# A change to a kernel

A Trainium2 kernel in Tile. Each change is traced through the code before it is run; then its result is given, and at the end why.

## The inputs

From the reference program:

~~~python
D_MODEL = 1024
BATCH = 1
SEQ = 1024
DEPTH = 1
CHUNK = 64
Q_BLOCK = 128
MIX_WIDTH = D_MODEL
GLA_WIDTH = MIX_WIDTH // 2
DSA_WIDTH = MIX_WIDTH - GLA_WIDTH
GLA_HEADS = 4
GLA_DV = GLA_WIDTH // GLA_HEADS
GLA_DK = GLA_DV // 2
GLA_QK = GLA_HEADS * GLA_DK
GLA_LOWRANK = 16
GLA_TAU = 16.0
DSA_HEADS = 8
DSA_DH = DSA_WIDTH // DSA_HEADS
IDX_HEADS = 8
IDX_DIM = 64
TOPK_MAX = 256
D_FF = 2816
LN_EPS = 1e-5
RMS_EPS = 1e-6
DEEPNORM_ALPHA = (2.0 * DEPTH) ** 0.25
DEEPNORM_BETA = (8.0 * DEPTH) ** -0.25
IN_SPLITS = (GLA_QK, GLA_QK, GLA_WIDTH, GLA_WIDTH, GLA_LOWRANK,
             DSA_WIDTH, DSA_WIDTH, DSA_WIDTH, IDX_HEADS * IDX_DIM, IDX_DIM, IDX_HEADS)
IN_TOTAL = 2 * GLA_QK + 2 * GLA_WIDTH + GLA_LOWRANK + 3 * DSA_WIDTH + IDX_HEADS * IDX_DIM + IDX_DIM + IDX_HEADS
kernel_name = "hymba_gla_dsa_macaron_deepnorm"
_drawn_inputs = setup_inputs
def setup_inputs(seed: int = 0) -> dict:
    key = jax.random.key(seed)
    ks = jax.random.split(key, 17)
    nrm = lambda k, shape, fan_in, gain=1.0: jax.random.normal(k, shape, jnp.float32) * (gain * fan_in ** -0.5)
    return {
        "x": jax.random.normal(ks[0], (BATCH, SEQ, D_MODEL), jnp.float32),
        "w_in": nrm(ks[1], (DEPTH, D_MODEL, IN_TOTAL), D_MODEL),
        "w_gla_a2": nrm(ks[2], (DEPTH, GLA_LOWRANK, GLA_QK), GLA_LOWRANK),
        "b_gla_a": 0.1 * jax.random.normal(ks[3], (DEPTH, GLA_QK), jnp.float32),
        "gla_norm_g": 1.0 + 0.02 * jax.random.normal(ks[4], (DEPTH, GLA_DV), jnp.float32),
        "w_out": nrm(ks[5], (DEPTH, MIX_WIDTH, D_MODEL), MIX_WIDTH, DEEPNORM_BETA),
        "ffn1_w_gu": nrm(ks[6], (DEPTH, D_MODEL, 2 * D_FF), D_MODEL),
        "ffn1_w_down": nrm(ks[7], (DEPTH, D_FF, D_MODEL), D_FF, DEEPNORM_BETA),
        "ffn2_w_gu": nrm(ks[8], (DEPTH, D_MODEL, 2 * D_FF), D_MODEL),
        "ffn2_w_down": nrm(ks[9], (DEPTH, D_FF, D_MODEL), D_FF, DEEPNORM_BETA),
        "ln1_g": 1.0 + 0.02 * jax.random.normal(ks[10], (DEPTH, D_MODEL), jnp.float32),
        "ln1_b": 0.02 * jax.random.normal(ks[11], (DEPTH, D_MODEL), jnp.float32),
        "ln2_g": 1.0 + 0.02 * jax.random.normal(ks[12], (DEPTH, D_MODEL), jnp.float32),
        "ln2_b": 0.02 * jax.random.normal(ks[13], (DEPTH, D_MODEL), jnp.float32),
        "ln3_g": 1.0 + 0.02 * jax.random.normal(ks[14], (DEPTH, D_MODEL), jnp.float32),
        "ln3_b": 0.02 * jax.random.normal(ks[15], (DEPTH, D_MODEL), jnp.float32),
    }
def setup_inputs(seed=0):
    import zlib
    import numpy as np
    out = dict(_drawn_inputs(seed))
    spreads = {}
    factors = {'b_gla_a': 6.666,
     'gla_norm_g': 24.136,
     'ln2_g': 2.863,
     'ln2_b': 2.716,
     'ln3_g': 8.246,
     'ln3_b': 8.229}
    for name, (base, spread) in spreads.items():
        noise = np.random.default_rng([zlib.crc32(name.encode()), seed]).standard_normal(out[name].shape)
        drawn = base * np.exp(spread * noise) if base else spread * noise
        out[name] = __import__('jax').numpy.asarray(drawn.astype(out[name].dtype))
    for name, factor in factors.items():
        out[name] = (out[name] * factor).astype(out[name].dtype)
    return out
~~~

## The kernel

This version passes the check below. Parts that the changes do not touch are left out, as marked.

~~~python
from contextlib import ExitStack, contextmanager
import concourse.bass as bass
import concourse.tile as tile
from concourse import mybir
from concourse.masks import make_identity
F32 = mybir.dt.float32
F32R = mybir.dt.float32r
BF16 = mybir.dt.bfloat16
F16 = mybir.dt.float16
I32 = mybir.dt.int32
U8 = mybir.dt.uint8
AF = mybir.ActivationFunctionType
ALU = mybir.AluOpType
PSUM = bass.MemoryType.PSUM
DRAM = bass.MemoryType.DRAM
P = 128
T = 1024
D = 1024
KD = D // P
FF = 2816
NF = FF // P
NB = T // P
HT = T // 2
HP = P // 2
TOPK = 256
ALPHA = 2.0**0.25
LN_EPS = 1e-5
RMS_EPS = 1e-6
NEG = -3.0e38
DROP = -(2.0**100)
RING = 6
# ... lines 32 to 37 stand in the diff
        self.pool = pool
        self.descs = []
        self.made = []
        self.spare = ()
        self.more = None
        self.turn = 0
    def add(self, view, loads, clear=False):
        self.descs.append((view, loads, clear))
        return len(self.descs) - 1
    def need(self, first, last, ring=RING):
        top = min(first + ring - 1, len(self.descs) - 1)
        assert last <= top
        while len(self.made) <= top:
            self._make(len(self.made))
    def _make(self, i):
        nc = self.nc
        view, loads, clear = self.descs[i]
        raw = self.raw(f"raw{i}")
        hi, lo = self.pair(i)
        if clear:
            nc.gpsimd.memset(raw, 0.0)
        for dst, src in loads:
            nc.sync.dma_start(dst(view(raw)), src)
        nc.scalar.activation(hi, raw, AF.Copy)
        if i in self.spare:
            for c in range(0, 1024, 256):
                nc.gpsimd.tensor_sub(lo[:, c : c + 256], raw[:, c : c + 256], hi[:, c : c + 256])
        else:
            nc.vector.tensor_sub(lo, raw, hi)
        self.made.append((view(hi), view(lo)))
    def get(self, i):
        return self.made[i]
    def raw(self, name):
        self.turn += 1
        pool = self.more if self.more and self.turn % 2 else self.pool
        return pool.tile([P, 1024], F32, tag="raw", name=name, bufs=2)
    def pair(self, name):
        return [
            self.pool.tile([P, 1024], F32R, tag=t, name=f"{t}{name}", bufs=RING) for t in ("whi", "wlo")
        ]
    def split(self, dst, src):
        hi, lo = dst
        self.nc.scalar.activation(hi, src, AF.Copy)
        self.nc.vector.tensor_sub(lo, src, hi)
def v_cols(t):
    return t.rearrange("p (k f) -> p k f", k=KD)
def v_rows(t):
    return t.rearrange("p (k f) -> p k f", k=2)
def v_flat(t):
    return t
def whole(v):
    return v
class Block:
    def __init__(self, ctx, tc, aps):
        self.ctx = ctx
        self.tc = tc
        self.nc = tc.nc
        self.a = aps
        nc = self.nc
        E = ctx.enter_context
        self.const = E(tc.tile_pool(name="const", bufs=1))
        self.small = E(tc.tile_pool(name="small", bufs=3))
        self.dram = E(tc.tile_pool(name="dram", bufs=1, space=DRAM))
        self.wpool = E(tc.tile_pool(name="wpool", bufs=1))
        edge = E(tc.tile_pool(name="edge", bufs=1, side="right"))
        edge.tile([P, 96], U8, name="edge")
        self.ps_pj = E(tc.tile_pool(name="ps_pj", bufs=2, space=PSUM))
        self.ps_tp = E(tc.tile_pool(name="ps_tp", bufs=2, space=PSUM))
        self.ident = self.const.tile([P, P], F32, name="ident")
        make_identity(nc, self.ident)
        self.neghalf = self.const.tile([P, 4], F32, name="neghalf")
        nc.gpsimd.memset(self.neghalf, -0.5)
# ... lines 110 to 116 left out
        self.turn = 0
# ... lines 118 to 120 left out
    def in_order(self, *engines):
        body = self.nc.cur_bb.bb.instructions
        last = body[-1]
        yield
        body = self.nc.cur_bb.bb.instructions
        start = next(k for k in reversed(range(len(body))) if body[k] is last) + 1
        prev = {}
        for i in body[start:]:
            if i.engine in (engines or (mybir.EngineType.PE,)) and i.name not in self.loose:
                if i.engine in prev:
                    self.tc.add_manual_dep(
                        i,
                        prev[i.engine].name,
                        mybir.DependencyInfo(mybir.DependencyClass.NoSync, mybir.DependencyReason.DATA),
                        reason="in_order",
                    )
                prev[i.engine] = i
    @contextmanager
    def any_order(self):
        last = self.nc.cur_bb.bb.instructions[-1]
        yield
        body = self.nc.cur_bb.bb.instructions
        start = next(k for k in reversed(range(len(body))) if body[k] is last) + 1
        self.loose.update(i.name for i in body[start:])
    @contextmanager
    def behind(self, first, engine):
        last = self.nc.cur_bb.bb.instructions[-1]
        yield
        body = self.nc.cur_bb.bb.instructions
        start = next(k for k in reversed(range(len(body))) if body[k] is last) + 1
        i = next(i for i in body[start:] if i.engine == engine)
        assert first.engine == engine
        self.tc.add_manual_dep(
            i,
            first.name,
            mybir.DependencyInfo(mybir.DependencyClass.NoSync, mybir.DependencyReason.DATA),
            reason="behind",
        )
# ... lines 159 to 168 left out
    def split_T(self, src, b, xT, k0=0, k1=KD, bank=None):
# ... lines 170 to 172 left out
        for g in range(k0, k1, 4):
            pool, tag, n = bank or (self.ps_tp, "tp", 2)
            pt = pool.tile([P, 4, P], F32, tag=tag, name=self.uid("tp"), bufs=n)
            for j in range(4):
                nc.tensor.transpose(pt[:, j, :], src[:, (g + j) * P : (g + j + 1) * P], self.ident)
# ... lines 178 to 187 left out
    def rsqrt(self, dst, src, n):
        self.nc.gpsimd.tensor_tensor(dst, src, self.neghalf[:, :n], ALU.pow)
    def bcast_row(self, pool, src, name):
        t = pool.tile([P, D], F32, tag=name, name=self.uid(name), bufs=1)
        self.tc.keep_in_program_order(self.nc.sync.dma_start(t, src.to_broadcast([P, D])))
# ... lines 193 to 202 left out
    def layer_norm(self, t, g_bc, b_bc, st, scale=1.0):
# ... lines 204 to 211 left out
        for c in range(2):
            cs = slice(c * 512, (c + 1) * 512)
            nc.vector.scalar_tensor_tensor(t[:, cs], t[:, cs], rs, b_bc[:, cs], ALU.mult, ALU.add)
    DOWN = (("A11", "11"), ("A12", "21"), ("S2", "T2"), ("S4", "22"), ("S1", "T1"), ("S3", "T3"), ("A22", "T4"))
    def two_sums(self, hl, first, second):
        for i, name in enumerate((first, second)):
            self.sums[name] = [t[:, 4 * i : 4 * i + 4, :] for t in hl]
    def turn_in(self, src, j, name):
        pt = self.ps_tp.tile([P, 4, P], F32, tag="tp", name=self.uid("tp"))
        for k in range(4):
            self.nc.tensor.transpose(pt[:, k, :], src[:, k * P : (k + 1) * P], self.ident)
        g, b = self.affine
        for k in range(4):
            r = 4 * (int(name[0]) - 1) + k
            self.nc.scalar.activation(
                src[:, k * P : (k + 1) * P], pt[:, k, :], AF.Identity, bias=b[:, r : r + 1], scale=g[:, r : r + 1]
            )
        self.split_turned(src, j, name)
    def split_turned(self, src, j, name):
        dst = [t[:, :, j * P : (j + 1) * P] for t in self.sums[name]]
        self.w.split(dst, src.rearrange("p (k t) -> p k t", k=4))
    def split_in(self, src, j, name):
        self.w.split([t[:, j, :] for t in self.sums[name]], src)
# ... lines 235 to 251 left out
    def plain_weights(self, r, between=None):
        out = {}
        for k, t in enumerate(r, 1):
            hl = [q.rearrange("p (k f) -> p k f", k=4) for q in self.w.pair(self.uid("q"))]
            if between:
                for j in range(4):
                    self.w.split([q[:, j, :] for q in hl], t[:, j, :])
                    between(4 * k - 4 + j)
            else:
                self.w.split(hl, t)
# ... lines 262 to 264 left out
    def quad_weights(self, r, out):
        G = self.nc.gpsimd
        a11, a21, a12, a22 = [t[:, :, f * P : (f + 1) * P] for t in r for f in range(2)]
        for srcs in ((("A11", a11), ("A12", a12)), (("A22", a22),)):
            hl = [t.rearrange("p (s k f) -> p s k f", s=2, k=4) for t in self.w.pair(self.uid("q"))]
            for i, (name, src) in enumerate(srcs):
                out[name] = [t[:, i] for t in hl]
                self.w.split(out[name], src)
# ... lines 273 to 277 left out
        for names, t in ((("S4", "S1"), r[1]), (("S2", "S3"), r[0])):
# ... lines 279 to 281 left out
            self.w.split(hl, t)
# ... lines 283 to 295 left out
    def bank(self, ps):
        pool, tag, n = ((ps, "y", 2), (ps, "z", 2), (self.ps_pj, "pj", 2))[self.turn % 3]
        self.turn += 1
# ... lines 299 to 332 left out
    def gate_up(self, w_gu, first, fills, ps, cp, h_dram, w_down, t_dram):
# ... lines 334 to 338 left out
            self.fill = list(items)
        def quad(g, i):
            a = {}
            w = self.quad_weights(self.quad_raw(w_gu, i * FF + 2 * g * P), a)
            next(w)
            return self.quad(a, w, ps, cp)
        def store(g, h, spare):
            a11, a12, a21, a22 = h
            s1, s2, s4 = spare
            V.tensor_add(s1, a12, a22)
            V.tensor_sub(s2, s1, a11)
            V.tensor_sub(a12, a11, a12)
            V.tensor_sub(s4, a21, s2)
            left = {"A11": a11, "A12": a21, "A22": a22, "S1": s1, "S2": s2, "S3": a12, "S4": s4}
            for m, (name, _) in enumerate(self.DOWN):
                nc.sync.dma_start(h_dram[g][m], left[name])
            for i in range(g - 2 if g < 6 else g - 1, g if g > 4 else g - 1):
                if i >= 0:
                    self.down_sums(w_down, t_dram, i)
        fill(fills[0])
        h = {}
        for c in "12":
            for i, a in enumerate(first):
                banks = [self.bank(ps) for _ in range(2)]
                for k in "12":
                    for j in range(4):
                        for f in range(2):
                            ends = [(k, j) == ("1", 0), (k, j) == ("2", 3)]
                            self.step_of(banks[f], a[f"A{f + 1}{k}"], k + c, j, *ends)
                for f in range(2):
                    if i == 0:
                        t = h[f, c] = self.c_tile(cp, "c")
                        nc.scalar.activation(t, banks[f], AF.Silu)
                    else:
                        V.tensor_mul(h[f, c], h[f, c], banks[f])
        fill(fills[1])
        begun = quad(1, 0)
        next(begun)
        assert not self.fill
        yield
        store(0, [h[f, c] for f in range(2) for c in "12"], [self.c_tile(cp, "s") for _ in range(3)])
        for g in range(1, NF // 2):
            prods = []
            for i in range(2):
                prods.append(list(begun or quad(g, i))[-1])
                begun = None
                if i == 0:
                    for t in prods[0]:
                        nc.scalar.activation(t, t, AF.Silu)
            for t, q in zip(*prods):
                V.tensor_mul(t, t, q)
            store(g, prods[0], prods[1][:3])
        self.down_sums(w_down, t_dram, NF // 2 - 1)
    def down_sums(self, w_down, t_dram, i):
        nc = self.nc
        G = nc.gpsimd
        r = []
        for j in range(2):
            t = self.w.raw(self.uid("rt"))
            f = 2 * i + j
            nc.sync.dma_start(t, w_down[f * P : (f + 1) * P, :])
            r.append(t)
        (b11, b12), (b21, b22) = [(t[:, :512], t[:, 512:]) for t in r]
        G.tensor_sub(b11, b12, b11)
        G.tensor_sub(b12, b22, b12)
        G.tensor_sub(b22, b22, b11)
        G.tensor_sub(b21, b21, b22)
        for j in range(2):
            nc.sync.dma_start(t_dram[i][j], r[j])
    def down(self, w_down, h_dram, t_dram, ps, load, after_block, after_all=None, ordered=None, room=None):
        nc = self.nc
        V = nc.vector
# ... lines 411 to 417 stand in the diff
            if name[0] == "T":
                j, c = {"T1": (0, 0), "T3": (0, 1), "T4": (1, 0), "T2": (1, 1)}[name]
                right = t_dram[i][j]
            else:
                j, c = [int(k) - 1 for k in name]
                f = 2 * i + j
                right = w_down[f * P : (f + 1) * P, :]
            if pool:
                hl = [pool.tile([P, 1024], F32R, tag=k, name=self.uid(k), bufs=more) for k in ("dhi", "dlo")]
                t = hl[1].bitcast(F32)
            else:
                t = self.w.raw(self.uid("rd"))
            nc.sync.dma_start(t[:, :HT], h_dram[i][m])
            nc.sync.dma_start(t[:, HT:], right[:, c * 512 : (c + 1) * 512])
# ... lines 432 to 437 stand in the diff
                made.append(prepare(*divmod(len(made), ng)))
# ... lines 439 to 447 stand in the diff
            lh, ll = [x[:, r * P : (r + 1) * P] for x in hl]
            wh, wl = [x[:, HT:][:, cols] for x in hl]
            bank = bank[:, cols]
            for n, (left, right) in enumerate(((lh, wh), (lh, wl), (ll, wh))):
                nc.tensor.matmul(bank, left, right, start=(i == 0 and n == 0), stop=(i == ng - 1 and n == 2))
        def res(c, y):
            V.scalar_tensor_tensor(c, c, 2.0 * ALPHA, y, ALU.mult, ALU.add)
        def inc(c, y):
            V.tensor_add(c, c, y)
        def stat(b, c):
            V.bn_stats(stats[b][:, c, :], acc[b][:, c * 512 : (c + 1) * 512])
        def finish(name, r, p):
            a1, a2 = [acc[r][:, c * 512 : (c + 1) * 512] for c in range(2)]
            b1, b2 = [acc[4 + r][:, c * 512 : (c + 1) * 512] for c in range(2)]
            if name == "A11":
                nc.scalar.activation(u[r], p, AF.Copy)
            elif name == "A12":
                res(a1, p)
            elif name == "S2":
                inc(u[r], p)
            elif name == "S4":
                res(a2, p)
            elif name == "S1":
                inc(a2, p)
                res(b2, p)
            elif name == "S3":
                inc(b2, p)
                res(b1, p)
            elif name == "A22":
                if room and r == 3:
                    for h, c in enumerate(halves):
                        if h:
                            p = self.ps_pj.tile([P, 512], F32, tag="pj", name=self.uid("pd"), bufs=2)
                        add_all(p, c)
                        inc(b1[:, c], p[:, c])
                        V.bn_stats(quarters[:, h, :], b1[:, c])
                    after_block(4 + r, acc, quarters)
                    return
                inc(b1, p)
                rest.append(lambda: (stat(4 + r, 0), after_block(4 + r, acc, stats[4 + r])))
                if not ordered:
                    rest.pop()()
        def follow(name, r):
            a1, a2 = [acc[r][:, c * 512 : (c + 1) * 512] for c in range(2)]
            b1, b2 = [acc[4 + r][:, c * 512 : (c + 1) * 512] for c in range(2)]
            if name == "A12":
                inc(a1, u[r])
                stat(r, 0)
            elif name == "S4":
                inc(a2, u[r])
            elif name == "S1":
                inc(b2, u[r])
                stat(r, 1)
                after_block(r, acc, stats[r])
            elif name == "S3":
                inc(b1, u[r])
                if room and r == 3:
                    for h, c in enumerate(halves):
                        V.bn_stats(quarters[:, 2 + h, :], b2[:, c])
                else:
                    stat(4 + r, 1)
        tail = more or 3
        halves = [slice(c, c + 256) for c in (0, 256)]
        quarters = self.small.tile([P, 4, 6], F32, tag="st4", name=self.uid("st4"), bufs=1) if room else None
        turns = [(b, k) for b in range(4) for k in (0, 4)] if after_all else []
        stats = [self.stats[:, b] for b in range(NB)]
        rest = []
        acc = None
        for m, (name, _) in enumerate(self.DOWN):
            pools = ((self.ps_tp, "tp"), (self.ps_pj, "pj")) if m % 2 else ((ps, "z"), (ps, "y"))
            out = [pool.tile([P, 512], F32, tag=t, name=self.uid("pd"), bufs=2) for pool, t in pools for _ in range(2)]
            ends = range(ng - (tail if m == last else 2), ng)
            pinned = ExitStack()
            if m == last and ordered:
                ordered.enter_context(self.in_order())
                pinned.enter_context(self.in_order(mybir.EngineType.Activation, mybir.EngineType.DVE))
            def add_all(bank, cols):
                for i in range(ng):
                    add(bank, 3, last, i, cols)
            if m == last and room:
                pinned.enter_context(self.in_order())
            for turn, grp in enumerate((range(0, 2), *([i] for i in range(2, ends[0])), ends)):
                upto(m * ng + grp[-1] + 3)
                if m in (3, 4) and turn % 2 == 0:
                    ahead()
                if grp is ends:
                    while turns and m == last:
                        after_all(*turns.pop(0), acc)
                    if not room:
                        pinned.close()
                for r in range(4):
                    for i in grp:
                        if not (room and m == last and r == 3):
                            add(out[r], r, m, i)
                    if grp is ends:
                        finish(name, r, out[r])
                if m == last and turns:
# ... lines 545 to 551 stand in the diff
                follow(name, r)
        return rest, acc
    def mixer_units(self, w_in, w_out):
        add = self.w.add
        def cols(c0):
            return w_in[:, c0 : c0 + P].rearrange("(k p) f -> p k f", p=P)
        u = {}
        u["m"] = add(
            v_cols,
            [
                (lambda v: v[:, :, 0 : C_END - C_IK], w_in[:, C_IK:C_END].rearrange("(k p) f -> p k f", p=P)),
                (lambda v: v[:, :, R_GA : R_GA + 16], w_in[:, C_GA : C_GA + 16].rearrange("(k p) f -> p k f", p=P)),
            ],
            clear=True,
        )
        u["iq"] = [add(v_cols, [(whole, cols(C_IQ + t * P))]) for t in range(4)]
        def gla_units(p):
            u["gq", p] = add(v_cols, [(whole, cols(C_GQ + p * P))])
            u["gk", p] = add(v_cols, [(whole, cols(C_GK + p * P))])
            grp = []
            for j in range(4):
                rows = w_in[j * 256 : (j + 1) * 256, :]
                grp.append(
                    add(
                        v_rows,
                        [
                            (
                                lambda v, o=o: v[:, :, o : o + 256],
                                rows[:, c + p * 256 : c + p * 256 + 256].rearrange("(k p) f -> p k f", p=P),
                            )
                            for o, c in ((0, C_GV), (256, C_GG))
                        ],
                    )
                )
            u["gvg", p] = grp[0]
        u["dk"] = [add(v_cols, [(whole, cols(C_DK + t * P))]) for t in range(4)]
        gla_units(0)
        grp = []
        for j in range(4):
            rows = w_in[j * 256 : (j + 1) * 256, C_DV : C_DV + 512]
            grp.append(add(v_rows, [(whole, rows.rearrange("(k p) f -> p k f", p=P))]))
        u["dv"] = grp[0]
        gla_units(1)
        u["dq"] = [add(v_cols, [(whole, cols(C_DQ + t * P))]) for t in range(4)]
        u["out"] = []
        for c in range(2):
            first = None
            for j in range(4):
                i = add(
                    v_rows,
                    [
                        (
                            whole,
                            w_out[j * 256 : (j + 1) * 256, c * 512 : (c + 1) * 512].rearrange(
                                "(k p) f -> p k f", p=P
                            ),
                        )
                    ],
                )
                first = i if first is None else first
            u["out"].append(first)
        return u
    def proj_feat(self, u, i, xT, m=P):
        return list(self.proj_steps(u, i, xT, m))[-1]
    def proj_steps(self, u, i, xT, m=P):
        nc = self.nc
        xh, xl = xT[0][i], xT[1][i]
        wh, wl = self.w.get(u)
        pt = self.unit_bank("pf")
        for k in range(KD):
            nc.tensor.matmul(pt[:m], wh[:, k, :m], xh[:, k, :], start=(k == 0), stop=False)
            nc.tensor.matmul(pt[:m], wh[:, k, :m], xl[:, k, :], start=False, stop=False)
# ... lines 624 to 630 left out
    def tok_steps(self, u, b, xT):
# ... lines 632 to 635 left out
        for k in range(KD):
            wh, wl = self.w.get(u + k // 2)
# ... lines 638 to 641 left out
    def index_parts(self, u, xT, ip, mT, between, later):
# ... lines 643 to 647 left out
        for i in range(2):
# ... lines 649 to 658 left out
            next(between, None)
            for t in range(4):
# ... lines 661 to 667 left out
                next(between, None)
# ... lines 669 to 683 left out
    def index_scores(self, b, parts, wI, ip, sp, ps, scores):
# ... lines 685 to 687 left out
        sc = scores[b] = sp.tile([P, n], F32, name=f"score{b}")
# ... lines 689 to 707 left out
    def search_keys(self, scores, keep, sp, tp):
        nc = self.nc
        V = nc.vector
        turn = sp.tile([P, 32], I32, name="turn")
        for i in range(31):
            nc.gpsimd.memset(turn[:, i : i + 1], (1 << i) | (1 << i >> 1))
        nc.gpsimd.memset(turn[:, 31:32], 1 << 30)
        V.tensor_scalar(turn[:, 31:32], turn[:, 31:32], -1, None, ALU.bitwise_xor)
        state = []
        for gi, grp in enumerate(((2, 3, 4, 5), (6,), (7,))):
            s = {"blocks": grp, "act": gi >= 1, "id": gi, "n": (grp[-1] + 1) * P}
            t = keep.tile([P, 3, len(grp)], I32, name=f"search{gi}")
            s.update((k, t[:, j, :]) for j, k in enumerate(("ge", "thr", "cnt")))
            state.append(s)
        def count(s, value):
            count = s["cnt"].bitcast(F32)
            for j, b in enumerate(s["blocks"]):
# ... lines 725 to 730 left out
                else:
                    junk = sp.tile([P, s["n"]], U8, tag=f"junk{s['id']}", name=self.uid("junk"), bufs=1)
# ... lines 733 to 739 left out
        for s in state:
            count(s, -1.0)
            V.tensor_scalar(s["thr"], s["ge"], turn[:, 31:32], None, ALU.bitwise_xor)
        for p in range(30, -1, -1):
            for s in state:
                count(s, float(1 << p))
                xor = (ALU.bitwise_xor, ALU.bitwise_xor)
                if len(s["blocks"]) == 1:
                    V.tensor_scalar(s["thr"], s["thr"], turn[:, p : p + 1], s["ge"], *xor)
                else:
                    V.scalar_tensor_tensor(s["thr"], s["thr"], turn[:, p : p + 1], s["ge"], *xor)
# ... lines 751 to 811 left out
    def gla_pair(self, p, g, gp, go, sgp, ps, masks, consts, o_dram):
# ... lines 813 to 885 left out
        for i in range(2):
# ... lines 887 to 893 left out
            for step, L in enumerate((0, 64, 32, 16, 8, 4, 2, 1)):
# ... lines 895 to 901 left out
                if L == 0:
# ... lines 903 to 914 left out
                    self.begun.append(nc.cur_bb.bb.instructions[-1])
# ... lines 916 to 1001 left out
    def attend(self, kst, vt, bias, q_dram, qp, ep, tp, rp, steps, begin, turn, end):
# ... lines 1003 to 1072 left out
        def spread(b, dsa):
            rc = rp.tile([P, 16], F32, tag="rc", name=self.uid("rc"), bufs=2)[:, :8]
            V.reciprocal(rc, sums.pop(b))
            self.settled = nc.cur_bb.bb.instructions[-1]
            pool, tag, n = (ps, "sp", 1) if b < 3 else (self.ps_tp, "tp", 2)
# ... lines 1078 to 1094 left out
        pools = ExitStack()
# ... lines 1096 to 1098 left out
        with self.in_order():
            for x, n in enumerate((3, 3, 2)):
                logits(x)
                for _ in range(n):
                    next(steps)
            self.unit = unit
            for _ in range(2):
                next(steps)
            for p in range(4 * NB):
# ... lines 1108 to 1114 left out
                n = STEPS.get(p, 0)
                for j in range(2):
                    turned(2 * p + j)
                    if j and p in TURNS:
                        turn(TURNS[p], cats[TURNS[p]], (ps, "sp", 1))
# ... lines 1120 to 1123 left out
                    for _ in range((n + j) // 2):
                        next(steps)
                settle(p)
        pools.close()
        assert next(steps, None) is None
    def run(self):
# ... lines 1130 to 1133 left out
        self.w.spare = range(um["gvg", 0], um["out"][0] + 4)
        x1_dram = self.dram.tile([T, D], F32, name="x1_dram")
        og_dram = self.dram.tile([T, 512], F32, name="og_dram")
        q_dram, k_dram = [
            [[self.dram.tile([512, HT], F32, name=f"{t}_{s}{i}") for s in ("hi", "lo")] for i in range(2)]
            for t in ("q", "k")
        ]
        dv_dram = [self.dram.tile([HT, 512], F32, name=f"dv_dram{i}") for i in range(2)]
        with tc.tile_pool(name="masks", bufs=1, reuse_waits="tile") as mkp:
            masks = self.gla_masks(mkp)
        h_dram = [
            [self.dram.tile([7, P, HT], F32, name=f"h{n}_dram{g}") for g in range(NF // 2)] for n in range(2)
        ]
        t_dram = [
            [self.dram.tile([2, P, D], F32, name=f"t{n}_dram{g}") for g in range(NF // 2)] for n in range(2)
        ]
        x2_dram = self.dram.tile([T, D], F32, name="x2_dram")
        firsts, seconds = range(NB // 2), range(NB // 2, NB)
        def front(n, first, t, held, left, ps, early, fed):
            V, G = nc.vector, nc.gpsimd
            def turned(j, name):
                src = {"T1": (j, 0), "T3": (j + 4, 0), "T2": (j + 4, 1), "T4": (j, 1)}
                src.update({"21": (j, 1), "12": (j + 4, 0), "22": (j + 4, 1)})
                def item():
                    if name == "T3":
                        V.tensor_sub(t(j, 0), t(j + 4, 0), t(j, 0))
                        G.tensor_sub(t(j + 4, 0), t(j + 4, 1), t(j + 4, 0))
                        V.tensor_sub(t(j + 4, 1), t(j + 4, 1), t(j, 0))
                        G.tensor_sub(t(j, 1), t(j, 1), t(j + 4, 1))
                    if (j, name) == (0, "T1"):
                        held.pop().close()
                        pool = left.enter_context(tc.tile_pool(name=f"t1_{n}", bufs=1, reuse_waits="tile"))
                        self.sums["T1"] = [pool.tile([P, 4, HT], F32R, name=f"t1{p}_{n}") for p in ("h", "l")]
                    if n == 1:
                        self.split_in(t(*src[name]), j, name)
                    elif name[0] == "T":
                        self.split_turned(t(*src[name]), j, name)
                    else:
                        self.turn_in(t(*src[name]), j, name)
                    if (j, name) == (3, "T4"):
                        held.pop().close()
                        cp.append((left.enter_context(tc.tile_pool(name=f"prod{n}", bufs=1, reuse_waits="tile")), 8))
                return item
            def spread(at, gap, items):
                return [(at + int(gap * i), turned(*item)) for i, item in enumerate(items)]
            cp = [(left.enter_context(tc.tile_pool(name=f"early{n}", bufs=1, reuse_waits="tile")), 6)]
            self.made_c = 0
            self.sums["T4"] = self.sums["12"]
            plain = [(j, name) for j in range(4) if j + 4 not in fed for name in ("12", "22")]
            pairs = [[(j, name) for name in ("T3", "T2")] for j in range(4)]
            soon = [item for j in range(len(fed)) for item in pairs[j]]
            later = [item for j in range(len(fed), 4) for item in pairs[j]] + [(j, "T1") for j in range(4)]
            rest = soon + plain
            fills = (
                spread(2, 2, early) + spread(32 - int(2.75 * len(rest)), 2.75, rest) + spread(34, 27 / len(later), later),
                spread(2, 2, [(j, "T4") for j in range(4)]),
            )
            work = self.gate_up(
                a[f"ffn{n}_w_gu"][0], first, fills, ps, cp, h_dram[n - 1], a[f"ffn{n}_w_down"][0], t_dram[n - 1]
            )
            next(work)
            return work
        def back(n, ps, src, norm, after_block, *more):
            kept, st = ExitStack(), ExitStack()
            pools = {
                t: x.enter_context(tc.tile_pool(name=f"{t}{n}", bufs=1, side="right", reuse_waits="tile"))
                for x, t in ((kept, "ln"), (kept, "acc_b"), (st, "acc_a"), (st, "u"))
            }
            ln = []
            def load():
                acc = [pools["acc_a" if b < 4 else "acc_b"].tile([P, D], F32, name=f"acc{n}_{b}") for b in range(NB)]
# ... lines 1205 to 1214 stand in the diff
                            yield
                        if not ln:
                            ln.extend(self.bcast_row(pools["ln"], a[f"{norm}_{t}"], f"{t}_bc") for t in ("g", "b"))
                return acc, [pools["u"].tile([P, HT], F32, name=f"u{n}_{r}") for r in range(4)], pieces()
            room = st.enter_context(tc.tile_pool(name="late_pairs", bufs=1, reuse_waits="tile")) if n == 2 else None
            rest = self.down(
                a[f"ffn{n}_w_down"][0], h_dram[n - 1], t_dram[n - 1], ps, load, lambda b, acc, st: after_block(b, acc, ln, st), *more, room=room
            )
            st.close()
            return rest, kept
        def two_pools(name):
            held, tiles = [], {}
            for which, bs in (("first", firsts), ("second", seconds)):
                held.append(ExitStack())
                pool = held[-1].enter_context(tc.tile_pool(name=f"{name}_{which}", bufs=1, side="right", reuse_waits="tile"))
                tiles.update((b, pool.tile([P, D], F32, name=f"{name}{b}")) for b in bs)
            return held, tiles
        def half_pair(pool, name):
            return [pool.tile([P, KD, HT], F32R, name=f"{name}{p}") for p in ("h", "l")]
        def more_raw(n):
            st = ExitStack()
            st.callback(lambda: setattr(self.w, "more", None))
            self.w.more = st.enter_context(tc.tile_pool(name=f"raw{n}", bufs=1, side="right", reuse_waits="tile"))
            return st
        self.sums = {}
        ff_stack = ExitStack()
        raw_stack = more_raw(1)
        ps_ff = ff_stack.enter_context(tc.tile_pool(name="ps_ff1", bufs=1, space=PSUM, reuse_waits="tile"))
        with ExitStack() as st:
            xp = st.enter_context(tc.tile_pool(name="sums1", bufs=1, reuse_waits="tile"))
            for names in (("11", "21"), ("22", "12"), ("T2", "T3")):
                self.two_sums(half_pair(xp, f"b{names[0]}_"), *names)
            held, xin = two_pools("xin")
            w_gu = a["ffn1_w_gu"][0]
            def t(b, half):
                return xin[b][:, half * 512 : half * 512 + 512]
            def load(c, j, half):
                k = 4 * half + j
                nc.sync.dma_start(t(4 * c + j, half), a["xT"][k * P : (k + 1) * P, c * 512 : (c + 1) * 512])
            raw = [self.quad_raw(w_gu, 0, (0, 1), lambda f: load(0, f % 4, f // 4)), self.quad_raw(w_gu, FF)]
            for half in range(2):
                for j in range(4):
                    load(1, j, half)
            with self.in_order():
                warm = self.ps_tp.tile([P, P], F32, tag="tp", name="warm")
                for _ in range(6):
                    nc.tensor.matmul(warm, self.ident, self.ident, start=True, stop=True)
                self.split_in(t(0, 0), 0, "11")
                first = [self.plain_weights(raw[0], lambda j: j < 3 and self.split_in(t(j + 1, 0), j + 1, "11"))]
                first.append(self.plain_weights(raw[1]))
                work = front(1, first, t, held, st, ps_ff, [(j, "21") for j in range(4)], ())
            for _ in work:
                pass
        xp_stack = ExitStack()
        self.xpool = xp_stack.enter_context(tc.tile_pool(name="xpool", bufs=1, reuse_waits="tile"))
        x1T = self.new_xT()
        def norm1(b, acc, ln, st):
            self.layer_norm(acc[b], *ln, st, scale=0.5)
            nc.sync.dma_start(x1_dram[b * P : (b + 1) * P, :], acc[b])
        ordered = ExitStack()
        rest, kept = back(1, ps_ff, x[0], "ln1", norm1, lambda b, k, acc: self.split_T(acc[b], b, x1T, k, k + 4), ordered)
        ff_stack.close()
        cat_stack = ExitStack()
        with ExitStack() as s2:
            bp = s2.enter_context(tc.tile_pool(name="bias", bufs=1, reuse_waits="tile"))
            sp = bp
            bias = {b: bp.tile([P, (b + 1) * P], BF16, name=f"bias{b}") for b in range(TOPK // P)}
            one = bp.tile([P, 64], F16, name="one")[:, :1]
            nc.gpsimd.memset(one, 1.0)
            for b in range(TOPK // P):
                nc.gpsimd.memset(bias[b], 0.0)
                nc.gpsimd.memset(bias[b][0:64, b * P + 64 : (b + 1) * P], DROP)
            with ExitStack() as s3:
                mp = s3.enter_context(tc.tile_pool(name="mix", bufs=1, reuse_waits="tile"))
                ps = [
                    s3.enter_context(tc.tile_pool(name=f"ps_mix{i}", bufs=2, space=PSUM, reuse_waits="tile"))
# ... lines 1291 to 1301 left out
                s4 = ExitStack()
                ip = [s4.enter_context(tc.tile_pool(name="idx0", bufs=1, reuse_waits="tile"))]
                rest, acc = rest
                def turned():
                    for b in range(4, NB):
                        rest[b - 4]()
                        if b > 4:
                            self.split_T(acc[b - 1], b - 1, x1T)
                        yield
                    self.split_T(acc[b], b, x1T)
                scores, later = {}, []
                parts = self.index_parts(um, x1T, ip, mT, turned(), later)
                next(parts)
# ... lines 1315 to 1318 left out
                def early(parts):
                    self.index_weights(mT, wI, 0)
                    for b in range(TOPK // P, 4):
                        yield from self.index_scores(b, parts, wI, ip[2], sp, ps, scores)
                later.append(early)
                parts = next(parts)
# ... lines 1325 to 1340 left out
                with s4:
                    self.index_weights(mT, wI, 1)
                    side = dk_items()
                    for b in range(4, NB):
                        for _ in range(2):
                            next(side)
                        for _ in self.index_scores(b, parts, wI, ip[2], sp, ps, scores):
# ... lines 1348 to 1419 left out
                next(side)
                items = gla_items(1)
                for _ in range(4):
                    next(items)
# ... lines 1424 to 1428 left out
                with self.in_order():
                    for _ in range(20):
                        next(fill)
                    for n in (3, 5, 5, 6, 6, 6, 6, 9, 4, 0, 0, 0) + (6,) * 6 + (3, 3, 0, 0, 0, 0):
                        next(side)
                        for _ in range(n):
                            next(fill)
# ... lines 1436 to 1438 left out
                for b in scores:
                    big = lambda: tp.tile([P, T], F32, tag="work", name=self.uid("keep"), bufs=1)
                    with self.behind(self.begun[b - 7], mybir.EngineType.DVE) if b in (5, 6) else ExitStack():
# ... lines 1442 to 1444 left out
            q0, vp, e0, e1, tp, e2, q1, rp = [
                s2.enter_context(tc.tile_pool(name=n, bufs=1, reuse_waits="tile"))
# ... lines 1447 to 1458 left out
            def load_keys(b0, b1):
                i, c0, c1 = b0 // 4, b0 % 4 * P, (b1 - 1) % 4 * P + P
                for e in range(2):
                    for j in range(2):
                        r0 = 64 * (e ^ j)
                        src = k_dram[i][j][:, c0:c1].rearrange("(q e d) t -> e d q t", e=2, d=64)
                        nc.sync.dma_start(kst[e][r0 : r0 + 64, :, b0 * P : b1 * P].bitcast(F32), src[e])
            def load_values(b0, b1):
                i = b0 // 4
                rows = dv_dram[i][b0 % 4 * P : (b1 - 1) % 4 * P + P, :]
                nc.sync.dma_start(vt[i][:, b0 % 4 : (b1 - 1) % 4 + 1, :], rows.rearrange("(b t) f -> t b f", t=P))
            loads = ExitStack()
            loads.enter_context(self.in_order(mybir.EngineType.SP))
# ... lines 1472 to 1475 left out
            cat, c0, late = [], [], []
# ... lines 1477 to 1486 left out
            def turn(b, c, bank):
# ... lines 1488 to 1492 left out
            def end(b, c):
                if b in (2, 3):
                    e = (mybir.EngineType.SP, mybir.EngineType.Activation)[b - 2]
                    late.append(next(i for i in reversed(nc.cur_bb.bb.instructions) if i.engine == e))
# ... lines 1497 to 1511 left out
            self.attend(kst, vt, bias, q_dram, qp, ep, tp, rp, steps(), begin, turn, end)
            loads.close()
        with ExitStack() as st, ExitStack() as ff_stack:
            xp = st.enter_context(tc.tile_pool(name="sums2", bufs=1, reuse_waits="tile"))
            ln_stack = ExitStack()
# ... lines 1517 to 1524 left out
            for i in range(u + 4, u + 6):
                with self.behind(late[0], late[0].engine), self.behind(late[1], late[1].engine):
                    self.w.need(i, i, 1)
            for b in range(4, NB):
                self.split_T(cat[b], b, catT, k1=4)
                with self.behind(self.settled, mybir.EngineType.DVE):
# ... lines 1531 to 1540 left out
            held, acc = two_pools("x2_")
            for b in range(NB):
                nc.sync.dma_start(acc[b], x1_dram[b * P : (b + 1) * P, :])
# ... lines 1544 to 1546 left out
            first = [self.plain_weights(raw[0])]
            self.two_sums(half_pair(xp, "b2_"), "11", "21")
            self.turn = 0
            ps_ff = ff_stack.enter_context(tc.tile_pool(name="ps_ff2", bufs=1, space=PSUM, reuse_waits="tile"))
            ordered = ExitStack()
            ordered.enter_context(self.in_order())
            for b in range(NB):
                pt = self.proj_tok(u, b, catT)
                nc.vector.scalar_tensor_tensor(acc[b][:, 512:], acc[b][:, 512:], ALPHA, pt, ALU.mult, ALU.add)
                nc.vector.bn_stats(self.stats[:, b, 1, :], acc[b][:, 512:])
                self.normalize(acc[b], self.stats[:, b])
                nc.sync.dma_start(x2_dram[b * P : (b + 1) * P, :], acc[b])
                if b == 3:
                    self.two_sums(self.new_half(1), "22", "12")
                if b >= 2:
                    self.feed(b - 2, acc[b - 2])
            ln_stack.close()
            self.two_sums(self.new_half(0), "T2", "T3")
            first.append(self.plain_weights(raw[1]))
            work = front(2, first, lambda b, half: acc[b][:, half * 512 : half * 512 + 512], held, st, ps_ff, (), (4, 5))
# ... lines 1567 to 1571 left out
            def norm2(b, acc, ln, st):
                self.layer_norm(acc[b], *ln, st, scale=0.5)
                for c in range(2):
                    cs = slice(c * 512, (c + 1) * 512)
                    nc.sync.dma_start(out[0, b * P : (b + 1) * P, cs], acc[b][:, cs])
            back(2, ps_ff, x2_dram, "ln3", norm2)[1].close()
            raw_stack.close()
    def interleave(self, main, side, n, rest=True):
        for _ in main:
            for _ in range(n):
                next(side, None)
# ... lines 1583 to 1603 left out
def emit(tc, aps):
    with ExitStack() as ctx:
# ... lines 1606 to 1625 left out
~~~

## The check

Each version is built for the chip and then run in the instruction-level simulator with its race detector on. The run must end, and the outputs must be finite and agree with the reference within bounds. A version can fail by a data race, a semaphore race, a deadlock, NaN or inf, wrong values, a read of memory that it has not written, or a refusal by the build. The simulator fills memory that was never written with NaN and refuses most reads of bytes that still belong to an earlier tile. Tile gives a tile its slot at its first write; tiles of one tag take their slots in the order in which the code first writes them, while other ready work may be reordered; a deadlock over slots is found when the kernel is built.

## Change 1, to the kernel above

~~~diff
--- before.py
+++ after.py
@@ -32,6 +32,7 @@
 C_GQ, C_GK, C_GV, C_GG, C_GA = 0, 256, 512, 1024, 1536
 C_DQ, C_DK, C_DV, C_IQ, C_IK, C_END = 1552, 2064, 2576, 3088, 3600, 3672
 R_IW, R_GA = 64, 96
+PIECES = {0: (4, 5, 6, 7), 1: (1, 4, 7), 2: (1, 4, 7), 3: (1, 4, 7), 4: (1, 4, 7)}
 class Weights:
     def __init__(self, tc, pool):
         self.nc = tc.nc
@@ -411,7 +412,7 @@
         ng = NF // 2
         last = len(self.DOWN) - 1
         made = []
-        late = {}
+        late, split = {}, []
         more = ng - 3 if room else 0
         def prepare(m, i, pool=None):
             name = self.DOWN[m][1]
@@ -432,6 +433,7 @@
             if not pool:
                 hl = self.w.pair(self.uid("d"))
             self.w.split(hl, t)
+            split[:] = nc.cur_bb.bb.instructions[-2:]
             return hl
         def upto(n):
             while len(made) < min(n, len(self.DOWN) * ng - more):
@@ -439,9 +441,9 @@
         def ahead():
             i = ng - more + len(late)
             if i < ng:
-                sp = mybir.EngineType.SP
+                sp, act, dve = mybir.EngineType.SP, mybir.EngineType.Activation, mybir.EngineType.DVE
                 first = next(k for k in reversed(nc.cur_bb.bb.instructions) if k.engine == sp)
-                with self.in_order(sp), self.behind(first, sp):
+                with self.in_order(sp), self.behind(first, sp), self.behind(split[0], act), self.behind(split[1], dve):
                     late[i] = prepare(last, i, room)
         def add(bank, r, m, i, cols=slice(0, HT)):
             hl = late[i] if m == last and i in late else made[m * ng + i]
@@ -545,7 +547,7 @@
                     after_all(*turns.pop(0), acc)
                 if acc is None:
                     acc, u, pieces = load()
-                elif m < 4 and grp is not ends and (turn % 2 if m else turn > 3):
+                elif grp is not ends and (m < 4 and (turn % 2 if m else turn > 3) if not room else turn in PIECES.get(m, ())):
                     next(pieces)
             pinned.close()
             for r in range(4):
@@ -1205,10 +1207,13 @@
                 if n == 2:
                     rows = [self.bcast_row(pools["u"], a[f"ln2_{t}"], f"x2_{t}") for t in ("g", "b")]
                 def pieces():
+                    sp = mybir.EngineType.SP
                     for b0, c in ((0, 0), (0, 1), (4, 1), (4, 0)):
                         cs = slice(c * 512, (c + 1) * 512)
                         for b in range(b0, b0 + 4):
-                            nc.sync.dma_start(acc[b][:, cs], src[b * P : (b + 1) * P, cs])
+                            first = next(k for k in reversed(nc.cur_bb.bb.instructions) if k.engine == sp)
+                            with self.behind(first, sp) if n == 2 and (b0 or c) else ExitStack():
+                                nc.sync.dma_start(acc[b][:, cs], src[b * P : (b + 1) * P, cs])
                             if n == 2:
                                 nc.gpsimd.tensor_mul(acc[b][:, cs], acc[b][:, cs], rows[0][:, cs])
                                 nc.gpsimd.tensor_add(acc[b][:, cs], acc[b][:, cs], rows[1][:, cs])
~~~

### Trace

**Step 1. The diff, hunk by hunk.**
1. `PIECES` is a new module constant, a table from `m` to a tuple of `turn` values.
2. `split = []` joins `late` in `down`. It holds instruction objects and no memory.
3. `prepare` stores `nc.cur_bb.bb.instructions[-2:]` after `self.w.split(hl, t)`.
4. `ahead` puts the late pair's Activation and DVE work behind `split[0]` and `split[1]`. Tags `dhi` and `dlo` are unchanged.
5. The condition for `next(pieces)` changes where `room` is set, which is `n == 2` only.
6. `pieces` puts loads 5 to 16 of `acc[b][:, cs]` behind the latest SP instruction when `n == 2`.

No shape, PSUM bank, pool, tag or explicit semaphore changes.

**Step 2. How many groups exist.** FF is 2816, so NF is 22 and `ng` is 11. With `room`, `more` is 8 and `tail` is 8. For `m` from 0 to 5, `ends` is `range(9, 11)`. Turn 0 is `range(0, 2)`, turns 1 to 7 are i = 2 to 8, and turn 8 is `ends`. Every turn named in `PIECES` (1, 4, 5, 6, 7) therefore exists and is not `ends`. At `m` = 6, `ends` is `range(3, 11)`, but `PIECES.get(6, ())` is empty, so nothing is asked of it.

**Step 3. Does the generator run dry, or stop short?** The old rule at `m` = 0 fires at turns 4 to 7, four times. At `m` = 1, 2 and 3 it fires at turns 1, 3, 5 and 7, twelve times, 16 in all. The new rule gives 4 at `m` = 0 and 3 at each of `m` = 1 to 4, again 16. The `yield` stands inside `for b in range(b0, b0 + 4)`, so the generator has 4 × 4 = 16 yields. The sixteenth `next` stops at the sixteenth yield: no StopIteration, and no load missing. Turn 0 of `m` = 0 takes the `if acc is None` branch, so `pieces` exists by turn 4.

For `n == 1`, the expression parses as `(m < 4 and (...)) if not room else (...)`, joined to `grp is not ends`. That is the old rule.

**Step 4. Is each quarter of `acc` loaded before its first reader in the trace?** This matters because a later load would overwrite a sum.
- After `m` = 0: 4 pieces, (0,0), meaning `acc[0..3]` columns 0 to 511. First use is `res(a1, p)` at A12, `m` = 1.
- After `m` = 1: 7. After `m` = 2: 10. Pieces 5 to 8, (0,1), are complete in `m` = 2. First use is `res(a2, p)` at S4, `m` = 3.
- After `m` = 3: 13. Pieces 9 to 12, (4,1), feed `res(b2, p)` at S1, `m` = 4. Number 12 is taken at `m` = 3 turn 4.
- Pieces 14, 15 and 16 come at `m` = 4 turns 1, 4 and 7, and `finish` runs only at turn 8. They fill `acc[5..7]` columns 0 to 511. Their first use is `res(b1, p)` at S3, `m` = 5.

The tightest quarter is (4,0), whose last piece is one turn before `ends` of `m` = 4 but a whole product before S3. S1's `finish` touches `a2` and `b2` only, and `follow` at S1 touches `b2` and hands block r to `after_block`. None of them reads `b1`.

**Step 5. The normalisation rows and `ln`.** `rows` is written by `bcast_row` in `load`, and its last readers are now the gpsimd multiply and add of piece 16 in `m` = 4. The pool `u` stays open until `st.close()` after `down`, so the rows outlive that. `ln` is filled when the generator resumes for piece 5, now at `m` = 1 turn 1. The first `after_block` is in `follow("S1", r)` at `m` = 4. `*ln` has both tiles by then.

**Step 6. Are the two recorded instructions the right ones?** `Weights.split` issues `self.nc.scalar.activation(hi, src, AF.Copy)` and then `self.nc.vector.tensor_sub(lo, src, hi)`. The last two list entries are hence Activation and DVE, in that order. `behind` asserts `first.engine == engine`, which both meet. Slices of the same list are already taken in `behind` by `body[start:]`. `split[:] =` mutates the closure's list, so it needs no `nonlocal`.

Is `split` empty at the first `ahead`? That call is at `m` = 3 turn 0, after more than 33 calls of `prepare`. In the `n == 1` pass, `i = ng - 0 + 0` is 11, `i < ng` is false, and `split` is not read.

**Step 7. What `behind` finds on leaving.** The body of the `with` is one `prepare` with `pool` given: two `nc.sync.dma_start`, one activation, one DVE subtraction. Each `next(i for i in body[start:] ...)` finds its engine. The arguments `split[0]` and `split[1]` are evaluated before `prepare` overwrites the list, so the edge points to the earlier pair and not to itself. Ten turns call `ahead` (five each in `m` = 3 and 4); eight make a pair and the last two fail `i < ng`. If no ordinary `prepare` came between, `split` holds the preceding late pair, which is also earlier.

**Step 8. Can the new edges close a cycle or starve a slot?** Every edge runs from a later traced instruction to an earlier one on the same engine. Take a late pair: its DMA writes `dlo`, its activation waits on that and on the older activation `split[0]`. The older activation needs its own DMAs and a `whi` slot, freed by matmuls of a pair six earlier. Those matmuls are earlier in the trace too. The late tags have `bufs=more`, eight slots for eight pairs, so no late pair waits for another's release.

For a piece, `first` is the latest SP instruction, such as the second load of a `prepare`. That load wants a `raw` slot, released by an earlier split. It does not depend on `acc[b]`. Could a piece hold something this load wants? The piece writes a tile in `acc_a` or `acc_b`, not tag `raw`. The traced order stays feasible under all edges, and first writes of one tag keep their code order. The suspected deadlock has no closing edge.

**Step 9. Data ordering.** The added edges are NoSync, so they prove no completion. The Trainium skill's DMA page says two DMAs on one queue are not ordered in completion. No access relies on that here: a piece reads `x2_dram` and writes `acc`, and the gpsimd multiply that reads `acc` is tracked by the tile's accesses. `res(b1, p)` at `m` = 5 follows the gpsimd add by the same tracking. The in-place form `t = hl[1].bitcast(F32)` is untouched: activation reads `t`, then DVE overwrites it.

**Step 10. `first` in `pieces`.** It is computed for `n == 1` as well, where an SP load certainly precedes. With `b0 or c` false it is unused. For pieces 5 to 16 the body holds exactly one SP DMA. Before piece 5 the latest SP instruction may be the `ln` broadcast, wrapped in `keep_in_program_order`. That adds another forward order only.

**Step 11. Weighing.** No operand, bank or address changes, so values depend only on the piece schedule. The riskiest new access is the load of `acc[7][:, 0:512]`, piece 16, now at `m` = 4 turn 7. It is closed by `res(b1, p)` standing under `name == "S3"`, `m` = 5. The remaining doubt is how the scheduler treats the extra edges on SP, Activation and DVE. Nothing printed turns them into a cycle, so the forecast is a pass.

Verdict before the run: it passes the check (chance of passing: 88 in 100).

### Result

The version passed the check. It also gave the right result on a Trainium2 chip.

## Why change 1 passed

A near version read memory that it had not written, or went out of bounds:

~~~text
RuntimeError: Attempt to read data for sbuf tensor acc2_4_15302 (id: 1931) accessed memory that's potentially conflicting with
  - t1l_2_12227 (line 1168, 
~~~

From that version to this one:

~~~diff
--- before.py
+++ after.py
@@ -33,5 +33,5 @@
 C_DQ, C_DK, C_DV, C_IQ, C_IK, C_END = 1552, 2064, 2576, 3088, 3600, 3672
 R_IW, R_GA = 64, 96
-PIECES = {0: (4, 5, 6, 7), 1: (1, 5, 9), 2: (1, 5, 9), 3: (1, 5, 9), 4: (1, 5, 9)}
+PIECES = {0: (4, 5, 6, 7), 1: (1, 4, 7), 2: (1, 4, 7), 3: (1, 4, 7), 4: (1, 4, 7)}
 class Weights:
     def __init__(self, tc, pool):
~~~

The easiest place to break is the count of `next(pieces)`. The generator yields once per load, 4 × 4 = 16 times, and no printed line drains it. With `ng` = 11 and `ends` = `range(9, 11)`, turns run 0 to 8 and turn 8 is `ends`, which `grp is not ends` excludes. `PIECES` with `(1, 4, 7)` gives 4 + 4 × 3 = 16, all before `res(b1, p)` at S3 (`m` = 5). This rule comes from the code.

The near version differs only in `(1, 5, 9)`. Turn 9 does not exist, so only 4 + 4 × 2 = 12 pieces were issued: quarters (0,0), (0,1) and (4,1). Quarter (4,0), columns 0 to 511 of `acc[4]` to `acc[7]`, was never loaded. The twelfth piece still came at `m` = 4 turn 5, before `res(b2, p)`, so S1 was served. The first reader of missing bytes is then likely `res(b1, p)` with r = 0, which reads `acc[4]`. The message names exactly `acc2_4_15302`, over bytes that still belong to `t1l_2_12227`. It does not name the reading instruction.

The trace in hindsight. The forecast was right. Steps 2, 3 and 4 decided it: turns 0 to 8, 16 yields against 16 calls, and each quarter complete before its first `res`. The recount agrees: the old rule gives 4 + 12, piece 12 falls at `m` = 3 turn 4, piece 16 at `m` = 4 turn 7, and ten turns call `ahead` for eight late pairs. Step 8 left the builder's treatment of the new edges partly to reasoning; the pass settles that they close no cycle. The chip run gave the right result too. Step 9's point, that NoSync edges prove no completion, stands on the code and the skill's DMA page.

To carry over. When a table of loop turns drives a generator of loads, count the turns that really exist and are not excluded, compare the total with the yields, and check that each part is loaded before its first reader.
